# A change to a kernel

A Trainium2 kernel in Tile for eight cores. Each change is traced through the code before it is run; then its result is given, and at the end why.

## The inputs

From the reference program:

~~~python
D_MODEL = 1024
BATCH = 1
SEQ = 1024
DEPTH = 2
CONV_WIDTH_MIX = D_MODEL // 2
CONV_GROUPS = 8
CONV_K = 3
DIFF_HEADS = 4
DIFF_HEAD_DIM = 64
DIFF_WIDTH = DIFF_HEADS * 2 * DIFF_HEAD_DIM
IN_WIDTH = 3 * CONV_WIDTH_MIX + 3 * DIFF_WIDTH
SPLITS = [CONV_WIDTH_MIX, 2 * CONV_WIDTH_MIX, 3 * CONV_WIDTH_MIX,
          3 * CONV_WIDTH_MIX + DIFF_WIDTH, 3 * CONV_WIDTH_MIX + 2 * DIFF_WIDTH]
Q_BLOCK = 128
ROPE_THETA = 10000.0
SUBLN_EPS = 1e-5
RWKV_HEAD = 64
RWKV_HEADS = D_MODEL // RWKV_HEAD
LORA_DECAY = 64
LORA_AAA = 64
LORA_MV = 32
LORA_GATE = 160
GN_EPS = 64e-5
D_FF = 2816
FFN_CONV_K = 3
DN_ALPHA = (2 * DEPTH) ** 0.25
DN_BETA = (8 * DEPTH) ** -0.25
LN_EPS = 1e-5
N_EVEN = (DEPTH + 1) // 2
N_ODD = DEPTH // 2
kernel_name = 'hybrid_shortconv_diffattn_rwkv7_deepnorm'
~~~

The reference program's inputs, by name, type and shape, before any split over the cores:

~~~text
x: bfloat16 [1, 1024, 1024]
ev_w_in: bfloat16 [1, 1024, 3072]
ev_conv_w: bfloat16 [1, 3, 512]
ev_lam_q1: bfloat16 [1, 64]
ev_lam_k1: bfloat16 [1, 64]
ev_lam_q2: bfloat16 [1, 64]
ev_lam_k2: bfloat16 [1, 64]
ev_subln_g: bfloat16 [1, 128]
ev_w_out: bfloat16 [1, 1024, 1024]
rw_mix: bfloat16 [1, 6, 1024]
rw_w_r: bfloat16 [1, 1024, 1024]
rw_w_k: bfloat16 [1, 1024, 1024]
rw_w_v: bfloat16 [1, 1024, 1024]
rw_w_o: bfloat16 [1, 1024, 1024]
rw_w0: bfloat16 [1, 1024]
rw_w1: bfloat16 [1, 1024, 64]
rw_w2: bfloat16 [1, 64, 1024]
rw_a0: bfloat16 [1, 1024]
rw_a1: bfloat16 [1, 1024, 64]
rw_a2: bfloat16 [1, 64, 1024]
rw_g1: bfloat16 [1, 1024, 160]
rw_g2: bfloat16 [1, 160, 1024]
rw_k_k: bfloat16 [1, 1024]
rw_k_a: bfloat16 [1, 1024]
rw_r_k: bfloat16 [1, 16, 64]
rw_gn_g: bfloat16 [1, 1024]
rw_gn_b: bfloat16 [1, 1024]
rw_v0: bfloat16 [0, 1024]
rw_v1: bfloat16 [0, 1024, 32]
rw_v2: bfloat16 [0, 32, 1024]
ffn_w_up: bfloat16 [2, 1024, 5632]
ffn_conv_w: bfloat16 [2, 3, 5632]
ffn_conv_b: bfloat16 [2, 5632]
ffn_w_down: bfloat16 [2, 2816, 1024]
ln1_g: bfloat16 [2, 1024]
ln1_b: bfloat16 [2, 1024]
ln2_g: bfloat16 [2, 1024]
ln2_b: bfloat16 [2, 1024]
~~~

## The kernel

This version passes the check below. Parts that the changes do not touch are left out, as marked.

~~~python
import numpy as np
import ml_dtypes
from concourse import mybir
import concourse.bass as bass
BF = mybir.dt.bfloat16
F32 = mybir.dt.float32
AF = mybir.ActivationFunctionType
OP = mybir.AluOpType
AX = mybir.AxisListType
ALPHA = 4.0 ** 0.25
G8 = [list(range(8))]
T0 = 8
# ... lines 13 to 20 left out
def _const_table():
    i = np.arange(128)
    cols = {}
# ... lines 24 to 52 left out
def _rope():
    inv = 1.0 / (10000.0 ** (np.arange(0, 64, 2, dtype=np.float32) / 64.0))
# ... lines 55 to 61 left out
    k.tc, k.nc, k.ins, k.outs = tc, nc, ins, outs
# ... lines 63 to 65 left out
def bank(k, pool, dt=F32, tag="b"):
    return pool.tile([128, 512 if dt == F32 else 1024], dt, name="bk_" + tag, tag=tag)
def alltoall(k, dst, src, stream):
    tc = k.tc
    with tc.collective(replica_groups=G8, shared_outs=[dst], sems=1, stream=stream) as cc:
        (r,) = cc.sems
        inc = cc.remote_dma_broadcast_einops(dst, src, remote_sem=r, rearrange="R p S f -> S p R f")
        cc.wait_inc(r, inc, acquire=[dst])
def allgather_xT(k, xT, xTl, stream):
    tc = k.tc
    dst = xT[:, :, T0:T0 + 1024].rearrange("p k (r t) -> p k r t", r=8)
    with tc.collective(replica_groups=G8, shared_outs=[dst], sems=1, stream=stream) as cc:
        (r,) = cc.sems
        inc = cc.remote_dma_broadcast_einops(dst, xTl, remote_sem=r, repeat="R p k t -> S p k R t")
# ... lines 80 to 82 left out
def body(k):
    tc, nc, ins, cp, wp = k.tc, k.nc, k.ins, k.cp, k.wp
# ... lines 85 to 101 left out
    k.half = cp.tile([128, 1], F32, name="half")
# ... lines 103 to 109 left out
    ffn(k, 1, k.xT, final=True)
    with tc.sbuf_pool(name="fin", bufs=1) as fp:
        fin = fp.tile([128, 8, 1024], BF, name="fin")
        with tc.collective(replica_groups=G8, shared_outs=[fin[:]], sems=1, stream="fin") as cc:
            (r,) = cc.sems
            inc = cc.remote_dma_broadcast_einops(fin[:], k.xres[:], remote_sem=r, repeat="R p f -> S p R f")
            cc.wait_inc(r, inc, acquire=[fin[:]])
        nc.sync.dma_start(out=k.outs[0][0].rearrange("(r p) d -> p r d", p=128), in_=fin[:])
def load_common(k, lp, pid):
    nc, ins, cp, wp, tc = k.nc, k.ins, k.cp, k.wp, k.tc
# ... lines 120 to 133 left out
def prep_common(k):
# ... lines 135 to 142 left out
        nc.tensor.transpose(pp[0:CW[j], j * 16:j * 16 + 16], k.prow[:, j * 128:j * 128 + CW[j]], k.c["ident"][0:16, 0:16])
    nc.tensor.transpose(pp[:, 64:72], k.vrow[:], k.c["ident"][0:8, 0:8])
# ... lines 145 to 151 left out
    k.b20 = cp.tile([128, 1], F32, name="b20")
    nc.vector.memset(k.b20[:], 0.5 * 20 * float(np.log(2.0)))
def load_wup(k, l):
    nc, ins, wp, pid = k.nc, k.ins, k.wp, k.pid
# ... lines 156 to 159 left out
def load_wdn(k, l, pool, xT):
    nc, ins = k.nc, k.ins
# ... lines 162 to 176 left out
def layer0_mixer(k, lp, pid):
    tc, nc, ins, cp, wp = k.tc, k.nc, k.ins, k.cp, k.wp
    ident = k.c["ident"]
    xtok = []
    for i in range(4):
        t = lp.tile([128, 2, 1024], BF, name=f"xtok{i}", tag="t4k", bufs=4)
        nc.sync.dma_start(out=t[:], in_=ins["x"][0, i * 256:(i + 1) * 256, :].rearrange("(a p) d -> p a d", p=128))
        xtok += [t[:, 0, :], t[:, 1, :]]
    w = lp.tile([128, 8, 448], BF, name="w_in")
    wi = ins["ev_w_in"][0].rearrange("(p k) c -> p k c", k=8)
# ... lines 187 to 193 left out
    nc.sync.dma_start(out=cwr[:], in_=ins["ev_conv_w"][0][:, bass.ds(pid * 64, 64)])
    lamv = lp.tile([128, 4, 64], BF, name="lamv")
    for i, n in enumerate(("ev_lam_q1", "ev_lam_k1", "ev_lam_q2", "ev_lam_k2")):
        nc.sync.dma_start(out=lamv[:, i, :], in_=ins[n][0:1, :].broadcast_to([128, 64]))
    subg16 = lp.tile([128, 1], BF, name="subg16")
    nc.sync.dma_start(out=subg16[:], in_=ins["ev_subln_g"][0].rearrange("(p o) -> p o", o=1))
# ... lines 200 to 204 left out
    nc.vector.tensor_scalar(out=subg[:], in0=subg16[:], scalar1=0.8, scalar2=None, op0=OP.mult)
# ... lines 206 to 209 left out
    nc.vector.tensor_reduce(out=lsum[:], in_=lpr[:], axis=AX.X, op=OP.add)
    lexp = lp.tile([128, 2], F32, name="lexp")
    nc.scalar.activation(out=lexp[:], in_=lsum[:], func=AF.Exp)
    nlam = lp.tile([128, 1], F32, name="nlam")
    nc.vector.scalar_tensor_tensor(out=nlam[:], in0=lexp[:, 1:2], scalar=-0.2, in1=lexp[:, 0:1], op0=OP.add, op1=OP.subtract)
    xT = new_xT(k, "xTx")
    with tc.psum_pool(name="psA", bufs=3) as pA, tc.psum_pool(name="psB", bufs=3) as pB:
        for i in range(8):
            p = bank(k, pB, BF)
            for kk in range(8):
                nc.tensor.transpose(p[:, kk * 128:(kk + 1) * 128], xtok[i][:, kk::8], ident)
            src = p[:].rearrange("p (k t) -> p k t", k=8)
            for q in range(2):
                dst = xT[q][:, :, T0 + i * 128:T0 + (i + 1) * 128]
                if i % 2:
                    nc.scalar.copy(out=dst, in_=src[:, 4 * q:4 * q + 4])
                else:
                    nc.vector.tensor_copy(out=dst, in_=src[:, 4 * q:4 * q + 4])
        cwp = bank(k, k.ps1, BF)
        nc.tensor.transpose(cwp[0:64, 0:3], cwr[:], ident[0:3, 0:3])
        cwc = lp.tile([64, 3], F32, name="cwc")
        nc.vector.tensor_copy(out=cwc[:], in_=cwp[0:64, 0:3])
        def proj(ps, c0, m, h):
            for kk in range(8):
                nc.tensor.matmul(ps[0:m, :], lhsT=w[:, kk, c0:c0 + m],
                                 rhs=xT[kk // 4][:, kk % 4, T0 + h * 512:T0 + h * 512 + 512], start=kk == 0, stop=kk == 7)
        qk = lp.tile([128, 1024], BF, name="qk")
        t1 = lp.tile([128, 1024], F32, name="t1", tag="t4k", bufs=4)
        t2 = lp.tile([128, 1024], F32, name="t2", tag="t4k", bufs=4)
        qT = lp.tile([64, 1024], BF, name="qT")
        kT = lp.tile([64, 1024], BF, name="kT")
        for h in range(2):
            s = slice(h * 512, h * 512 + 512)
            p = bank(k, pA)
            proj(p, 192, 128, h)
            nc.scalar.copy(out=qk[:, s], in_=p[:])
            nc.vector.tensor_mul(out=t1[:, s], in0=p[:], in1=rope[:, 0, s])
            p2 = bank(k, pA)
            nc.tensor.matmul(p2[:], lhsT=k.c["perm"], rhs=qk[:, s], start=True, stop=True)
            nc.vector.tensor_mul(out=t2[:, s], in0=p2[:], in1=rope[:, 1, s])
# ... lines 250 to 252 left out
        for g in range(2):
            p = bank(k, pB)
            for i in range(4):
                for kk in range(8):
                    nc.tensor.matmul(p[:, i * 128:(i + 1) * 128],
                                     lhsT=xT[kk // 4][:, kk % 4, T0 + (g * 4 + i) * 128:T0 + (g * 4 + i + 1) * 128],
                                     rhs=w[:, kk, 320:448], start=kk == 0, stop=kk == 7)
            nc.scalar.copy(out=V[:, g * 4:g * 4 + 4, :].rearrange("p a b -> p (a b)"), in_=p[:])
# ... lines 261 to 263 left out
        for h in range(2):
            s = slice(h * 512, h * 512 + 512)
            p = bank(k, pA)
            proj(p, 0, 128, h)
            nc.scalar.copy(out=gb[:, s], in_=p[0:64, :])
            nc.scalar.copy(out=gc[:, s], in_=p[64:128, :])
            p = bank(k, pA)
            proj(p, 128, 64, h)
# ... lines 272 to 275 left out
        nc.vector.tensor_scalar(out=c1[:], in0=u[:], scalar1=cwc[:, 2:3], scalar2=None, op0=OP.mult)
        nc.vector.scalar_tensor_tensor(out=c1[:, 1:], in0=u[:, :1023], scalar=cwc[:, 1:2], in1=c1[:, 1:], op0=OP.mult, op1=OP.add)
        nc.vector.scalar_tensor_tensor(out=c1[:, 2:], in0=u[:, :1022], scalar=cwc[:, 0:1], in1=c1[:, 2:], op0=OP.mult, op1=OP.add)
        nc.vector.tensor_mul(out=yaf, in0=c1[:], in1=gb[:])
        ya_r = lp.tile([64, 8, 128], BF, name="ya_r")
        alltoall(k, ya_r[:], ya[:], "c0")
    osend = lp.tile([128, 8, 128], F32, name="osend")
    o_r = lp.tile([128, 8, 128], F32, name="o_r")
    with tc.psum_pool(name="psS", bufs=2) as pS, tc.psum_pool(name="psT", bufs=2) as pT, tc.sbuf_pool(name="att", bufs=2) as at:
        for i in range(8):
            n = (i + 1) * 128
            S = pS.tile([128, 1024], F32, name="S")
            for c0 in range(0, n, 512):
                c1_ = min(c0 + 512, n)
                last = c1_ == n
                nc.tensor.matmul(S[:, c0:c1_], lhsT=qT[:, i * 128:(i + 1) * 128], rhs=kT[:, c0:c1_], start=True, stop=not last)
                if last:
                    nc.tensor.matmul(S[:, n - 128:n], lhsT=ident, rhs=k.c["causal"], start=False, stop=True)
            nm = at.tile([128, 1], F32, name="nm")
            nc.vector.tensor_reduce(out=nm[:], in_=S[:, 0:n], axis=AX.X, op=OP.max)
            nc.vector.tensor_scalar(out=nm[:], in0=nm[:], scalar1=-0.125, scalar2=None, op0=OP.mult)
            P = lp.tile([128, 1024], BF, name="P", tag="P", bufs=3)
            rs = at.tile([128, 1], F32, name="rs")
            nc.scalar.activation(out=P[:, 0:n], in_=S[:, 0:n], func=AF.Exp, bias=nm[:], scale=0.125, accum_out=rs[:])
            tp = bank(k, pT, BF)
            for j in range(i + 1):
                nc.tensor.transpose(tp[:, j * 128:(j + 1) * 128], P[:, j * 128:(j + 1) * 128], ident)
            PT = lp.tile([128, 1024], BF, name="PT", tag="PT", bufs=3)
            nc.vector.tensor_copy(out=PT[:, 0:n], in_=tp[:, 0:n])
            rr = at.tile([128, 1], F32, name="rr")
            nc.vector.reciprocal(out=rr[:], in_=rs[:])
            po = bank(k, k.ps1)
            for j in range(i + 1):
                nc.tensor.matmul(po[:, 0:128], lhsT=PT[:, j * 128:(j + 1) * 128], rhs=V[:, j, :], start=j == 0, stop=j == i)
            nc.scalar.activation(out=osend[:, i, :], in_=po[:, 0:128], func=AF.Copy, scale=rr[:])
        alltoall(k, o_r[:], osend[:], "a0")
        prep_common(k)
    with tc.psum_pool(name="psO", bufs=1) as pO, tc.psum_pool(name="psX", bufs=1) as pX:
        y = [pO.tile([128, 512], F32, name=f"y{h}") for h in range(2)]
# ... lines 315 to 318 left out
        nc.vector.scalar_tensor_tensor(out=oc[:], in0=o_r[:, 1::2, :], scalar=nlam[:], in1=o_r[:, 0::2, :], op0=OP.mult, op1=OP.add)
# ... lines 320 to 322 left out
        nc.vector.tensor_reduce(out=ss[:], in_=osq[:], axis=AX.X, op=OP.add)
        nc.vector.tensor_scalar(out=ss[:], in0=ss[:], scalar1=1.0 / 128, scalar2=1e-5, op0=OP.mult, op1=OP.add)
        rstd = lp.tile([128, 4], F32, name="orstd")
        nc.gpsimd.tensor_tensor(out=rstd[:], in0=ss[:], in1=k.half[:].broadcast_to([128, 4]), op=OP.pow)
        ob = lp.tile([128, 4, 128], BF, name="ob")
        nc.vector.tensor_mul(out=ob[:], in0=oc[:], in1=rstd[:].unsqueeze(2).broadcast_to([128, 4, 128]))
        tp = bank(k, k.ps1, BF)
        for h in range(4):
            nc.tensor.transpose(tp[:, h * 128:(h + 1) * 128], ob[:, h, :], ident)
        yb = lp.tile([128, 4, 128], BF, name="yb")
        nc.vector.tensor_scalar(out=yb[:].rearrange("p a b -> p (a b)"), in0=tp[:, 0:512], scalar1=subg[:], scalar2=None, op0=OP.mult)
# ... lines 334 to 336 left out
        layer_norm(k, y, 0, pX)
def layer_norm(k, y, s, pX, final=False):
    tc, nc = k.tc, k.nc
    lngb = k.lngb[s]
    z = k.ap.tile([128, 1024], F32, name="z", tag="z")
    st = k.ap.tile([128, 2, 6], F32, name="st", tag="st")
    mv = k.ap.tile([128, 2], F32, name="mv", tag="mv")
    for h in range(2):
        sl = slice(h * 512, h * 512 + 512)
        nc.vector.scalar_tensor_tensor(out=z[:, sl], in0=k.xres[:, sl], scalar=ALPHA, in1=y[h][:], op0=OP.mult, op1=OP.add)
        nc.vector.bn_stats(out=st[:, h, :], in_=z[:, sl])
    nc.vector.bn_aggr(out=mv[:], in_=st[:].rearrange("p a b -> p (a b)"))
    rs = k.ap.tile([128, 1], F32, name="lnrs", tag="lnrs")
    nc.vector.tensor_scalar(out=rs[:], in0=mv[:, 1:2], scalar1=1e-5, scalar2=None, op0=OP.add)
    nc.gpsimd.tensor_tensor(out=rs[:], in0=rs[:], in1=k.half[:], op=OP.pow)
    if not final:
        nmr = k.ap.tile([128, 1], F32, name="nmr", tag="nmr")
        nc.vector.tensor_scalar(out=nmr[:], in0=mv[:, 0:1], scalar1=rs[:], scalar2=-1.0, op0=OP.mult, op1=OP.mult)
        zv = z[:].rearrange("p (a k) -> p k a", k=8)
        xn = [k.ap.tile([128, 4, 128], BF, name=f"xn{q}", tag=f"xn{q}") for q in range(2)]
        nc.vector.tensor_scalar(out=xn[0][:], in0=zv[:, 0:4], scalar1=mv[:, 0:1], scalar2=rs[:], op0=OP.subtract, op1=OP.mult)
        nc.scalar.activation(out=xn[1][:], in_=zv[:, 4:8], func=AF.Identity, bias=nmr[:], scale=rs[:])
        xT = new_xT(k, f"xT{s + 1}_")
        xTl = [k.ap.tile([128, 4, 128], BF, name=f"xTl{q}", tag=f"xTl{q}") for q in range(2)]
        for q in range(2):
            for e in range(2):
                tp = bank(k, pX, BF, tag=f"t{q}{e}")
                for i in range(2):
                    nc.tensor.transpose(tp[:, i * 128:(i + 1) * 128], xn[q][:, 2 * e + i, :], k.c["ident"])
                for i in range(2):
                    src = tp[:, i * 128:(i + 1) * 128]
                    kk = 4 * q + 2 * e + i
                    g, b = k.lngT[:, s % 2, s // 2, kk:kk + 1], k.lnbT[:, s % 2, s // 2, kk:kk + 1]
                    if e:
                        nc.scalar.activation(out=xTl[q][:, 2 * e + i, :], in_=src, func=AF.Identity, bias=b, scale=g)
                    else:
                        nc.vector.tensor_scalar(out=xTl[q][:, 2 * e + i, :], in0=src, scalar1=g, scalar2=b, op0=OP.mult, op1=OP.add)
            allgather_xT(k, xT[q], xTl[q][:], f"x{s}{q}")
        k.xT, k.xTl = xT, xTl
    xr = k.ap.tile([128, 1024], BF, name=f"xres{s + 1}", tag="xres", bufs=2)
    if final:
        nc.vector.scalar_tensor_tensor(out=z[:], in0=z[:], scalar=mv[:, 0:1], in1=lngb[:, 0, :], op0=OP.subtract, op1=OP.mult)
        nc.vector.scalar_tensor_tensor(out=xr[:], in0=z[:], scalar=rs[:], in1=lngb[:, 1, :], op0=OP.mult, op1=OP.add)
    else:
        nc.vector.scalar_tensor_tensor(out=z[:], in0=z[:], scalar=mv[:, 0:1], in1=lngb[:, 0, :], op0=OP.subtract, op1=OP.mult)
        nc.vector.scalar_tensor_tensor(out=xr[:], in0=z[:], scalar=rs[:], in1=lngb[:, 1, :], op0=OP.mult, op1=OP.add)
    k.xres = xr
def ffn(k, l, xT, final=False):
    tc, nc = k.tc, k.nc
    acts = []
    with tc.sbuf_pool(name=f"wd{l}", bufs=1) as wd, tc.sbuf_pool(name=f"ffn{l}", bufs=2) as fp:
      wdn = load_wdn(k, l, wd, xT)
      with tc.psum_pool(name=f"psF{l}", bufs=3) as pF:
        hps = {}
        def up(j, g, q):
            if q == 0:
                hps[j, g] = pF.tile([128, 1024], F32, name="hp")
            for h in range(2):
                for kk in range(4):
                    nc.tensor.matmul(hps[j, g][0:CW[j], h * 512:h * 512 + 512], lhsT=k.wup[:, 4 * q + kk, g, j * 128:j * 128 + CW[j]],
                                     rhs=xT[q][:, kk, T0 + h * 512:T0 + h * 512 + 512], start=q == 0 and kk == 0, stop=q == 1 and kk == 3)
        for jg in ((0, 0), (0, 1), (1, 0)):
            up(*jg, 0)
        for j in range(3):
            cw = CW[j]
            branch = []
            for g in range(2):
# ... lines 404 to 411 left out
                for h in range(2):
                    s = slice(h * 512, h * 512 + 512)
                    nc.scalar.activation(out=acc[0:cw, s], in_=p[0:cw, s], func=AF.Identity, bias=w(3), scale=w(2))
                    a = max(h * 512, 1)
                    e = h * 512 + 512
                    nc.vector.scalar_tensor_tensor(out=acc[0:cw, a:e], in0=p[0:cw, a - 1:e - 1], scalar=w(1), in1=acc[0:cw, a:e], op0=OP.mult, op1=OP.add)
                    if h == 0:
                        nc.vector.tensor_copy(out=res[0:cw, 0:2], in_=acc[0:cw, 0:2])
                    a = max(h * 512, 2)
                    nc.vector.scalar_tensor_tensor(out=res[0:cw, a:e], in0=p[0:cw, a - 2:e - 2], scalar=w(0), in1=acc[0:cw, a:e], op0=OP.mult, op1=OP.add)
                branch.append(res)
            act = fp.tile([128, 8, 128], BF, name="act", tag="actj", bufs=3)
            af = act[:].rearrange("p a b -> p (a b)")
            for h in range(2):
                s = slice(h * 512, h * 512 + 512)
                sl = fp.tile([128, 512], BF, name="sl", tag="sl")
                nc.scalar.activation(out=sl[0:cw, :], in_=branch[0][0:cw, s], func=AF.Silu)
                nc.vector.tensor_mul(out=af[0:cw, s], in0=sl[0:cw, :], in1=branch[1][0:cw, s])
            ar = fp.tile([128, 8, 128], BF, name="ar", tag="arj", bufs=3)
            alltoall(k, ar[0:cw], act[0:cw], f"f{l}{j}")
            acts.append(ar)
      if l == 0:
          k.wo1 = k.wp.tile([128, 8, 1024], BF, name="wo1", tag="wo")
          nc.sync.dma_start(out=k.wo1[:], in_=k.ins["rw_w_o"][0].rearrange("(r p) c -> p r c", p=128))
          load_wup(k, 1)
          k.lngb += [load_lngb(k, 2)]
      else:
          k.lngb += [load_lngb(k, 3)]
      y = [bank(k, k.ps1) for h in range(2)]
      for j in range(3):
          for r in range(8):
              for h in range(2):
                  nc.tensor.matmul(y[h][:], lhsT=acts[j][0:CW[j], r, :], rhs=wdn[j][0:CW[j], r, h * 512:h * 512 + 512],
                                   start=j == 0 and r == 0, stop=j == 2 and r == 7)
      with_ps(k, y, l, final)
def with_ps(k, y, l, final):
    tc = k.tc
    with tc.psum_pool(name=f"psL{l}", bufs=1) as pX:
        layer_norm(k, y, l * 2 + 1, pX, final)
def load_l1(k):
    nc, ins, cp, wp = k.nc, k.ins, k.cp, k.wp
    mixT = cp.tile([128, 6, 8], BF, name="mixT")
    nc.sync.dma_start(out=mixT[:], in_=ins["rw_mix"][0].rearrange("i (p k) -> p i k", k=8))
    k.rkv = []
    for n, m in (("rw_w_r", 0), ("rw_w_k", 2), ("rw_w_v", 3)):
        wa = wp.tile([128, 8, 128], BF, name=n + "a")
        wb = wp.tile([128, 8, 128], BF, name=n + "b")
        nc.sync.dma_start(out=wa[:], in_=ins[n][0].rearrange("(p k) c -> p k c", k=8))
        nc.gpsimd.tensor_mul(out=wb[:], in0=wa[:], in1=mixT[:, m, :].unsqueeze(2).broadcast_to([128, 8, 128]))
        nc.gpsimd.tensor_sub(out=wa[:], in0=wa[:], in1=wb[:])
        k.rkv.append((wa, wb))
    la = wp.tile([128, 8, 288], BF, name="lora_a")
    lb = wp.tile([128, 8, 288], BF, name="lora_b")
    for n, m, o, wd in (("rw_w1", 1, 0, 64), ("rw_a1", 4, 64, 64), ("rw_g1", 5, 128, 160)):
        nc.sync.dma_start(out=la[:, :, o:o + wd], in_=ins[n][0].rearrange("(p k) c -> p k c", k=8))
        nc.gpsimd.tensor_mul(out=lb[:, :, o:o + wd], in0=la[:, :, o:o + wd], in1=mixT[:, m, :].unsqueeze(2).broadcast_to([128, 8, wd]))
    nc.gpsimd.tensor_sub(out=la[:], in0=la[:], in1=lb[:])
    k.la, k.lb = la, lb
    k.wa2 = wp.tile([128, 128], BF, name="wa2")
    nc.sync.dma_start(out=k.wa2[0:64, :], in_=ins["rw_w2"][0])
    nc.sync.dma_start(out=k.wa2[64:128, :], in_=ins["rw_a2"][0])
    k.g2 = wp.tile([128, 2, 128], BF, name="g2w")
    nc.sync.dma_start(out=k.g2[:, 0, :], in_=ins["rw_g2"][0, 0:128])
    nc.sync.dma_start(out=k.g2[0:32, 1, :], in_=ins["rw_g2"][0, 128:160])
    k.vrow = cp.tile([8, 128], BF, name="vrow")
    nc.vector.memset(k.vrow[:], 0.0)
    for i, n in enumerate(("rw_w0", "rw_a0", "rw_k_k", "rw_k_a", "rw_gn_g", "rw_gn_b")):
        nc.sync.dma_start(out=k.vrow[i:i + 1, :], in_=ins[n][0:1, :])
    nc.sync.dma_start(out=k.vrow[6:7, :], in_=ins["rw_r_k"][0].rearrange("h n -> (h n)").unsqueeze(0))
def lora_local(k, lp):
    tc, nc = k.tc, k.nc
    ls4 = lp.tile([128, 4, 128], BF, name="ls4")
    ls2 = lp.tile([32, 2, 128], BF, name="ls2")
    with tc.psum_pool(name="psLo", bufs=1) as pL:
        p4 = pL.tile([128, 512], F32, name="p4")
        p2 = pL.tile([128, 512], F32, name="p2")
        for i, w in enumerate((k.la, k.lb)):
            for c in range(3):
                m = 128 if c < 2 else 32
                o = p4[:, (2 * i + c) * 128:(2 * i + c + 1) * 128] if c < 2 else p2[0:32, i * 128:(i + 1) * 128]
                for kk in range(8):
                    nc.tensor.matmul(o, lhsT=w[:, kk, c * 128:c * 128 + m], rhs=k.xTl[kk // 4][:, kk % 4, :], start=kk == 0, stop=kk == 7)
        nc.scalar.copy(out=ls4[:].rearrange("p a b -> p (a b)"), in_=p4[:])
        nc.scalar.copy(out=ls2[:].rearrange("p a b -> p (a b)"), in_=p2[0:32, 0:256])
    k.lr4 = lp.tile([128, 4, T0 + 1024], BF, name="lr4")
    k.lr2 = lp.tile([32, 2, T0 + 1024], BF, name="lr2")
    nc.gpsimd.memset(k.lr4[:, :, 0:T0], 0.0)
    nc.gpsimd.memset(k.lr2[:, :, 0:T0], 0.0)
# ... lines 500 to 617 stand in the diff
            def turn(x, out, neg=False):
                p = pW.tile([128, CG, 64], BF, name="pt", tag="b")
                for j in range(CG):
                    for h in HS:
                        nc.tensor.transpose(p[h, j, :], x[h, cols(j)], c["ident"][h, h])
                if neg:
# ... lines 624 to 721 stand in the diff
~~~

## The check

Each version is built for the chip and then run in the instruction-level simulator with its race detector on. The run must end, and the outputs must be finite and agree with the reference within bounds. A version can fail by a data race, a semaphore race, a deadlock, NaN or inf, wrong values, a read of memory that it has not written, or a refusal by the build. The simulator fills memory that was never written with NaN and refuses most reads of bytes that still belong to an earlier tile. Tile gives a tile its slot at its first write; tiles of one tag take their slots in the order in which the code first writes them, while other ready work may be reordered; a deadlock over slots is found when the kernel is built. The race detector takes semaphore waits and drains, with what follows from them, as order. Queue order serves between TensorE's matmuls and transposes, except in the row-tile case below; on another engine it does not order a compute instruction's write after an earlier compute instruction's read, whatever the distance. It also counts as data races, when nothing orders them, two engines on one PSUM bank and 32-partition quadrant, reads included; two matmuls from different row tiles of one tiling mode into one bank and quadrant; and two Pool instructions in which different Q7 cores both read or both write the same 16 partitions, the cores being counted from each operand's start partition. A wait on an engine's compute instruction covers its earlier compute instructions. Most reads of SBUF or PSUM bytes last written under another tensor's name are refused, padding included.

## Change 1, to the kernel above

~~~diff
--- before.py
+++ after.py
@@ -500,118 +500,134 @@
     allgather_xT(k, k.lr4, ls4[:], "lo4")
     allgather_xT(k, k.lr2, ls2[:], "lo2")
 def layer1_mixer(k, lp):
-    tc, nc, ins = k.tc, k.nc, k.ins
-    ident, v_ = k.c["ident"], k.v
+    tc, nc = k.tc, k.nc
+    v_ = k.v
     lora_local(k, lp)
     xT = k.xT
     for q in range(2):
         nc.vector.memset(xT[q][:, :, 0:T0], 0.0)
-    T = lambda n, dt=BF, w=1024, tag=None: lp.tile([128, w], dt, name=n, tag=tag or n)
-    r, k0, v = T("r"), T("k0"), T("v")
-    kkn, sq = T("kkn"), T("sq")
-    sig, cs = T("sig", F32), T("cs", F32)
-    a, g = T("a"), T("g")
-    hwa, hg = T("hwa"), T("hg")
-    hg2 = lp.tile([32, 1024], BF, name="hg2")
     C0 = float(np.exp(-0.5))
-    P, Pi, Pp = T("P"), T("Pi"), T("Pp")
-    inv, ssm = T("inv"), T("ssm", F32)
-    PC = lp.tile([128, 16], F32, name="PC")
-    wo1 = k.wo1
-    with tc.psum_pool(name="psP", bufs=6) as pP:
+    HS = (slice(0, 64), slice(64, 128))
+    SL = (slice(0, 512), slice(512, 1024))
+    CG = 8
+    c = k.c
+    full = lambda n, dt=BF, tag=None: lp.tile([128, 1024], dt, name=n, tag=tag or n)
+    half = lambda n, dt=BF, tag=None, bufs=2: lp.tile([128, 512], dt, name=n, tag=tag or n, bufs=bufs)
+    zs = lp.tile([128, 8, 128], BF, name="zs")
+    zr = lp.tile([128, 8, 128], BF, name="zr")
+    zsf = zs[:].rearrange("p a b -> p (a b)")
+    brk = lp.tile([128, 128], BF, name="brk")
+    nc.vector.tensor_scalar(out=brk[:], in0=c["bones"], scalar1=v_["rk"], scalar2=None, op0=OP.mult)
+    st = {}
+    with tc.psum_pool(name="psW", bufs=4) as pW, tc.psum_pool(name="psPo", bufs=2) as pPo:
+        def proj_part(p, w, h, q):
+            for i in range(2):
+                for kk in range(4):
+                    nc.tensor.matmul(p[:], lhsT=w[i][:, 4 * q + kk, :], rhs=xT[q][:, kk, T0 - i + h * 512:T0 - i + h * 512 + 512],
+                                     start=q == 0 and i == 0 and kk == 0, stop=q == 1 and i == 1 and kk == 3)
+        def evac_k(p, h):
+            kkn, k0, sq = half("kkn"), half("k0"), half("sq")
+            ssm = half("ssm", F32)
+            nc.scalar.activation(out=sq[:], in_=p[:], func=AF.Square, scale=v_["kk"])
+            nc.vector.tensor_copy(out=k0[:], in_=p[:])
+            nc.scalar.activation(out=kkn[:], in_=p[:], func=AF.Copy, scale=v_["nkk"])
+            p2 = bank(k, pW)
+            nc.tensor.matmul(p2[:], lhsT=c["bones"], rhs=sq[:], start=True, stop=True)
+            nc.vector.tensor_scalar(out=ssm[:], in0=p2[:], scalar1=1e-24, scalar2=None, op0=OP.max)
+            st["kkn", h], st["k0", h], st["ssm", h] = kkn, k0, ssm
+        def evac(p, n, h):
+            t = half(n)
+            nc.scalar.copy(out=t[:], in_=p[:])
+            st[n, h] = t
         def proj(w, h):
-            p = bank(k, pP)
-            wa, wb = w
-            for kk in range(8):
-                nc.tensor.matmul(p[:], lhsT=wa[:, kk, :], rhs=xT[kk // 4][:, kk % 4, T0 + h * 512:T0 + h * 512 + 512], start=kk == 0, stop=False)
-            for kk in range(8):
-                nc.tensor.matmul(p[:], lhsT=wb[:, kk, :], rhs=xT[kk // 4][:, kk % 4, T0 - 1 + h * 512:T0 - 1 + h * 512 + 512], start=False, stop=kk == 7)
+            p = bank(k, pW)
+            proj_part(p, w, h, 0)
+            proj_part(p, w, h, 1)
             return p
-        for h in range(2):
-            s = slice(h * 512, h * 512 + 512)
-            p = proj(k.rkv[1], h)
-            nc.scalar.activation(out=kkn[:, s], in_=p[:], func=AF.Copy, scale=v_["nkk"])
-            nc.scalar.activation(out=sq[:, s], in_=p[:], func=AF.Square, scale=v_["kk"])
-            nc.vector.tensor_copy(out=k0[:, s], in_=p[:])
-            p = bank(k, pP)
-            nc.tensor.matmul(p[:], lhsT=k.c["bones"], rhs=sq[:, s], start=True, stop=True)
-            nc.vector.tensor_scalar(out=ssm[:, s], in0=p[:], scalar1=1e-24, scalar2=None, op0=OP.max)
-            p = proj(k.rkv[0], h)
-            nc.scalar.copy(out=r[:, s], in_=p[:])
-            p = proj(k.rkv[2], h)
-            nc.scalar.copy(out=v[:, s], in_=p[:])
+        wr, wk, wv = k.rkv
+        first = [bank(k, pW) for _ in range(3)]
+        todo = ((wk, 0), (wk, 1), (wr, 0))
+        for p, (w, h) in zip(first, todo):
+            proj_part(p, w, h, 0)
+        for p, (w, h) in zip(first, todo):
+            proj_part(p, w, h, 1)
+            if w is wk:
+                evac_k(p, h)
+            else:
+                evac(p, "r", h)
         A = lambda t, i, d=0: t[:, i, T0 - d:T0 - d + 1024]
+        hwa, hg = full("hwa"), full("hg")
+        hg2 = lp.tile([32, 1024], BF, name="hg2")
         nc.vector.tensor_add(out=hwa[:], in0=A(k.lr4, 0), in1=A(k.lr4, 2, 1))
         nc.vector.tensor_add(out=hg[:], in0=A(k.lr4, 1), in1=A(k.lr4, 3, 1))
         nc.vector.tensor_add(out=hg2[:], in0=A(k.lr2, 0), in1=A(k.lr2, 1, 1))
+        nc.scalar.activation(out=hg2[:], in_=hg2[:], func=AF.Sigmoid)
+        nc.scalar.activation(out=hg[:], in_=hg[:], func=AF.Sigmoid)
         nc.scalar.activation(out=hwa[0:64, :], in_=hwa[0:64, :], func=AF.Tanh)
-        nc.scalar.activation(out=hg[:], in_=hg[:], func=AF.Sigmoid)
-        nc.scalar.activation(out=hg2[:], in_=hg2[:], func=AF.Sigmoid)
+        evac(proj(wv, 0), "v", 0)
+        sig, a = full("sig", F32), full("a")
         for h in range(2):
-            s = slice(h * 512, h * 512 + 512)
-            p = bank(k, pP)
+            s = SL[h]
+            p = bank(k, pW)
             nc.tensor.matmul(p[:], lhsT=k.wa2[0:64, :], rhs=hwa[0:64, s], start=True, stop=True)
             nc.scalar.activation(out=sig[:, s], in_=p[:], func=AF.Sigmoid, bias=v_["w0"])
-            p = bank(k, pP)
+            p = bank(k, pW)
             nc.tensor.matmul(p[:], lhsT=k.wa2[64:128, :], rhs=hwa[64:128, s], start=True, stop=True)
             nc.scalar.activation(out=a[:, s], in_=p[:], func=AF.Sigmoid, bias=v_["a0"])
-            p = bank(k, pP)
-            nc.tensor.matmul(p[:], lhsT=k.g2[:, 0, :], rhs=hg[:, s], start=True, stop=False)
-            nc.tensor.matmul(p[:], lhsT=k.g2[0:32, 1, :], rhs=hg2[:, s], start=False, stop=True)
-            nc.scalar.copy(out=g[:, s], in_=p[:])
-        nc.vector.tensor_tensor_scan(out=cs[:], data0=k.c["reset"], data1=sig[:], initial=0.0, op0=OP.mult, op1=OP.add)
-        nc.vector.tensor_sub(out=sig[:], in0=cs[:], in1=sig[:])
-        nc.scalar.activation(out=ssm[:], in_=ssm[:], func=AF.Ln, scale=float(2 ** 20))
-        nc.scalar.activation(out=inv[:], in_=ssm[:], func=AF.Exp, scale=-0.5, bias=k.b20[:])
-        nc.scalar.activation(out=P[:], in_=cs[:], func=AF.Exp, scale=-C0)
-        nc.scalar.activation(out=Pi[:], in_=cs[:], func=AF.Exp, scale=C0)
-        nc.scalar.activation(out=Pp[:], in_=sig[:], func=AF.Exp, scale=-C0)
-        nc.scalar.activation(out=PC[:], in_=cs[:, 63::64], func=AF.Exp, scale=-C0)
-        kf, at, bt, kt, rt, rk, bv = T("kf"), T("at"), T("bt"), T("kt"), T("rt"), T("rk"), T("bv")
-        nc.vector.tensor_mul(out=kkn[:], in0=kkn[:], in1=inv[:])
-        nc.vector.tensor_mul(out=at[:], in0=kkn[:], in1=Pp[:])
-        nc.vector.tensor_mul(out=bt[:], in0=kkn[:], in1=Pi[:])
-        nc.vector.tensor_mul(out=bt[:], in0=bt[:], in1=a[:])
-        nc.vector.tensor_scalar(out=kf[:], in0=a[:], scalar1=v_["ka"], scalar2=v_["1mka"], op0=OP.mult, op1=OP.add)
-        nc.vector.tensor_mul(out=kf[:], in0=kf[:], in1=k0[:])
-        nc.vector.tensor_mul(out=kt[:], in0=kf[:], in1=Pi[:])
-        nc.vector.tensor_mul(out=rt[:], in0=r[:], in1=P[:])
-        nc.vector.scalar_tensor_tensor(out=rk[:], in0=r[:], scalar=v_["rk"], in1=kf[:], op0=OP.mult, op1=OP.mult)
+        g = full("g", tag="hwa")
         for h in range(2):
-            s = slice(h * 512, h * 512 + 512)
-            p = bank(k, pP)
-            nc.tensor.matmul(p[:], lhsT=k.c["bones"], rhs=rk[:, s], start=True, stop=True)
-            nc.vector.tensor_mul(out=bv[:, s], in0=p[:], in1=v[:, s])
-    zs = lp.tile([128, 8, 128], BF, name="zs")
-    zr = lp.tile([128, 8, 128], BF, name="zr")
-    wkv(k, lp, at, bt, kt, rt, v, PC, g, bv, zs)
-    alltoall(k, zr[:], zs[:], "z1")
-    with tc.psum_pool(name="psO1", bufs=1) as pO, tc.psum_pool(name="psX1", bufs=1) as pX:
-        y = [pO.tile([128, 512], F32, name=f"y1{h}") for h in range(2)]
-        for rr in range(8):
+            nc.scalar.activation(out=st["ssm", h][:], in_=st["ssm", h][:], func=AF.Ln, scale=float(2 ** 20))
+        def rest():
+            p = proj(wr, 1)
+            evac(p, "r", 1)
+            yield
+            p = proj(wv, 1)
+            evac(p, "v", 1)
+            yield
             for h in range(2):
-                nc.tensor.matmul(y[h][:], lhsT=zr[:, rr, :], rhs=wo1[:, rr, h * 512:h * 512 + 512], start=rr == 0, stop=rr == 7)
-        layer_norm(k, y, 2, pX)
-def wkv(k, lp, at, bt, kt, rt, v, PC, g, bv, zs):
-    tc, nc, c = k.tc, k.nc, k.c
-    NG, CG = 2, 8
-    HS = (slice(0, 64), slice(64, 128))
-    mask = lambda n: c[n].unsqueeze(1).broadcast_to([128, CG, 64])
-    zsf = zs[:].rearrange("p a b -> p (a b)")
-    S = lp.tile([128, 64], BF, name="S0", tag="S", bufs=3)
-    nc.vector.memset(S[:], 0.0)
-    with tc.psum_pool(name="psW", bufs=6) as pW:
-        def bankW():
-            return pW.tile([128, CG, 64], F32, name="pw", tag="b")
+                p = bank(k, pW)
+                nc.tensor.matmul(p[:], lhsT=k.g2[:, 0, :], rhs=hg[:, SL[h]], start=True, stop=False)
+                nc.tensor.matmul(p[:], lhsT=k.g2[0:32, 1, :], rhs=hg2[:, SL[h]], start=False, stop=True)
+                nc.scalar.copy(out=g[:, SL[h]], in_=p[:])
+                yield
         def mm(out, lhsT, rhs, start=True, stop=True):
             for h in HS:
                 nc.tensor.matmul(out[h], lhsT=lhsT[h], rhs=rhs[h], start=start, stop=stop)
-        def st(n, w=64):
-            return lp.tile([128, CG, w], BF, name=n, tag="w_" + n, bufs=2)
-        for gi in range(NG):
-            cols = lambda j: slice(gi * 512 + j * 64, gi * 512 + (j + 1) * 64)
+        def wt(n, w=64, bufs=2):
+            return lp.tile([128, CG, w], BF, name=n, tag="w_" + n, bufs=bufs)
+        mask = lambda n: c[n].unsqueeze(1).broadcast_to([128, CG, 64])
+        cols = lambda j: slice(j * 64, (j + 1) * 64)
+        S0 = lp.tile([128, 64], BF, name="S0", tag="S", bufs=3)
+        nc.vector.memset(S0[:], 0.0)
+        st["S"], st["next"] = S0, 0
+        def stream(gi):
+            s = SL[gi]
+            kkn, k0, ssm, r, v = (st[n, gi] for n in ("kkn", "k0", "ssm", "r", "v"))
+            cs = half("cs", F32)
+            nc.vector.tensor_tensor_scan(out=cs[:], data0=c["reset"][:, 0:512], data1=sig[:, s], initial=0.0, op0=OP.mult, op1=OP.add)
+            inv, P, Pi, Pp = half("inv"), half("P"), half("Pi"), half("Pp")
+            nc.scalar.activation(out=inv[:], in_=ssm[:], func=AF.Exp, scale=-0.5, bias=k.b20[:])
+            nc.vector.tensor_sub(out=sig[:, s], in0=cs[:], in1=sig[:, s])
+            yield
+            nc.scalar.activation(out=Pi[:], in_=cs[:], func=AF.Exp, scale=C0)
+            nc.scalar.activation(out=Pp[:], in_=sig[:, s], func=AF.Exp, scale=-C0)
+            at, bt, kt, rt, kf, rkf, bv = (half(n) for n in ("at", "bt", "kt", "rt", "kf", "rkf", "bv"))
+            nc.vector.tensor_mul(out=kkn[:], in0=kkn[:], in1=inv[:])
+            nc.vector.tensor_scalar(out=kf[:], in0=a[:, s], scalar1=v_["ka"], scalar2=v_["1mka"], op0=OP.mult, op1=OP.add)
+            nc.vector.tensor_mul(out=bt[:], in0=kkn[:], in1=a[:, s])
+            nc.vector.tensor_mul(out=kf[:], in0=kf[:], in1=k0[:])
+            yield
+            nc.scalar.activation(out=P[:], in_=cs[:], func=AF.Exp, scale=-C0)
+            PC = lp.tile([128, CG], F32, name="PC", tag="PC", bufs=2)
+            nc.scalar.activation(out=PC[:], in_=cs[:, 63::64], func=AF.Exp, scale=-C0)
+            nc.vector.tensor_mul(out=bt[:], in0=bt[:], in1=Pi[:])
+            nc.vector.tensor_mul(out=at[:], in0=kkn[:], in1=Pp[:])
+            nc.vector.tensor_mul(out=kt[:], in0=kf[:], in1=Pi[:])
+            nc.vector.tensor_mul(out=rt[:], in0=r[:], in1=P[:])
+            nc.gpsimd.tensor_mul(out=rkf[:], in0=r[:], in1=kf[:])
+            yield
             def prod(lt, rt_):
-                p = bankW()
+                p = pW.tile([128, CG, 64], F32, name="pw", tag="b")
                 for j in range(CG):
                     mm(p[:, j, :], lt[:, cols(j)], rt_[:, cols(j)])
                 return p
@@ -624,98 +640,143 @@
                     nc.scalar.activation(out=out, in_=p[:], func=AF.Copy, scale=-1.0)
                 else:
                     nc.scalar.copy(out=out, in_=p[:])
-            X, XT, AT = st("X"), st("XT"), st("AT")
+            def each(lt, rt_, w=64):
+                p = pW.tile([128, CG, w], F32, name="pw", tag="b")
+                for j in range(CG):
+                    mm(p[:, j, :], lt[:, j, :], rt_[:, j, :])
+                return p
+            X, XT, AT = wt(f"X{gi}"), wt(f"XT{gi}"), wt("AT")
             p = prod(bt, at)
-            nc.vector.tensor_copy(out=AT[:], in_=p[:])
-            nc.vector.tensor_mul(out=XT[:], in0=AT[:], in1=mask("nM0T"))
-            nc.vector.tensor_add(out=XT[:], in0=XT[:], in1=mask("eye64"))
+            nc.scalar.copy(out=AT[:], in_=p[:])
             p = prod(at, bt)
             nc.vector.tensor_mul(out=X[:], in0=p[:], in1=mask("nM0"))
+            nc.vector.tensor_mul(out=XT[:], in0=AT[:], in1=mask("nM0T"))
             nc.vector.tensor_add(out=X[:], in0=X[:], in1=mask("eye64"))
-            AKT, RBT, RKT = st("AKT"), st("RBT"), st("RKT")
-            p = prod(kt, at)
-            nc.vector.tensor_mul(out=AKT[:], in0=p[:], in1=mask("sT"))
-            p = prod(bt, rt)
-            nc.vector.tensor_mul(out=RBT[:], in0=p[:], in1=mask("niT"))
-            p = prod(kt, rt)
-            nc.vector.tensor_mul(out=RKT[:], in0=p[:], in1=mask("iT"))
-            R, Bt, Kt, Vt = st("R", 128), st("Bt"), st("Kt"), st("Vt")
-            turn(at, R[:, :, 0:64])
-            turn(bt, Bt[:], neg=True)
-            turn(kt, Kt[:])
-            turn(v, Vt[:])
-            p = bankW()
-            for j in range(CG):
-                mm(p[:, j, :], AKT[:, j, :], Vt[:, j, :])
-            nc.scalar.copy(out=R[:, :, 64:128], in_=p[:])
+            nc.vector.tensor_add(out=XT[:], in0=XT[:], in1=mask("eye64"))
+            def level_mask(l):
+                t = lp.tile([128, CG, 64], BF, name="Am", tag=f"Am{gi}", bufs=2)
+                nc.gpsimd.tensor_mul(out=t[:], in0=AT[:], in1=mask(f"nM{l}T"))
+                return t
+            Am = [level_mask(1)]
+            yield
+            AKT, RBT, RKT = wt("AKT"), wt("RBT"), wt("RKT")
+            R, Bt, Kt, Vt = wt("R", 128), wt("Bt"), wt("Kt"), wt("Vt")
+            def side():
+                p = prod(kt, at)
+                nc.vector.tensor_mul(out=AKT[:], in0=p[:], in1=mask("sT"))
+                turn(v, Vt[:])
+                yield
+                p = each(AKT, Vt)
+                nc.scalar.copy(out=R[:, :, 64:128], in_=p[:])
+                turn(at, R[:, :, 0:64])
+                yield
+                p = prod(bt, rt)
+                nc.vector.tensor_mul(out=RBT[:], in0=p[:], in1=mask("niT"))
+                turn(bt, Bt[:], neg=True)
+                yield
+                p = prod(kt, rt)
+                nc.vector.tensor_mul(out=RKT[:], in0=p[:], in1=mask("iT"))
+                turn(kt, Kt[:])
+                yield
+                p = bank(k, pW)
+                nc.tensor.matmul(p[:], lhsT=brk[:], rhs=rkf[:], start=True, stop=True)
+                nc.vector.tensor_mul(out=bv[:], in0=p[:], in1=v[:])
+                yield
+            sd = side()
             for l in range(1, 6):
-                Am = st("Am")
-                nc.vector.tensor_mul(out=Am[:], in0=AT[:], in1=mask(f"nM{l}T"))
-                p = bankW()
-                for j in range(CG):
-                    mm(p[:, j, :], Am[:, j, :], X[:, j, :])
-                Y = st("Y")
+                if l < 5:
+                    Am.append(level_mask(l + 1))
+                p = each(Am[l - 1], X)
+                Y = wt("Y")
                 nc.scalar.copy(out=Y[:], in_=p[:])
-                p = bankW()
-                for j in range(CG):
-                    mm(p[:, j, :], Y[:, j, :], XT[:, j, :])
+                next(sd, None)
+                yield
+                XTn = wt(f"XT{gi}")
+                p = each(Y, XT)
                 if l < 5:
-                    p2 = bankW()
-                    for j in range(CG):
-                        mm(p2[:, j, :], XT[:, j, :], Y[:, j, :])
-                    Xn = st("X")
+                    p2 = each(XT, Y)
+                    Xn = wt(f"X{gi}")
                     nc.vector.tensor_add(out=Xn[:], in0=p2[:], in1=X[:])
                     X = Xn
-                XTn = st("XT")
                 nc.vector.tensor_add(out=XTn[:], in0=p[:], in1=XT[:])
                 XT = XTn
-            W = st("W", 128)
+                yield
+            W = wt("W", 128)
             for q in range(2):
                 p = pW.tile([128, 4, 128], F32, name="pw2", tag="b")
                 for j in range(4):
                     mm(p[:, j, :], XT[:, q * 4 + j, :], R[:, q * 4 + j, :])
                 nc.scalar.copy(out=W[:, q * 4:q * 4 + 4, :], in_=p[:])
-            G, Q = st("G"), st("Q")
-            p = bankW()
-            for j in range(CG):
-                mm(p[:, j, :], W[:, j, 0:64], Bt[:, j, :])
+            yield
+            G, Q = wt("G"), wt("Q")
+            p = each(W[:, :, 0:64], Bt)
             nc.vector.tensor_add(out=G[:], in0=p[:], in1=mask("eye64"))
-            p = bankW()
-            for j in range(CG):
-                mm(p[:, j, :], W[:, j, 0:64], RBT[:, j, :])
-            nc.vector.tensor_add(out=Q[:], in0=p[:], in1=rt[:, gi * 512:gi * 512 + 512].rearrange("p (a b) -> p a b", b=64))
-            po = bankW()
-            for j in range(CG):
-                mm(po[:, j, :], RBT[:, j, :], W[:, j, 64:128], True, False)
-                mm(po[:, j, :], RKT[:, j, :], Vt[:, j, :], False, False)
-                mm(po[:, j, :], Q[:, j, :], S[:], False, True)
-                if gi * CG + j < 15:
-                    ps = k.ps1.tile([128, 64], F32, name="pS", tag="b")
-                    mm(ps[:], Bt[:, j, :], W[:, j, 64:128], True, False)
-                    mm(ps[:], Kt[:, j, :], Vt[:, j, :], False, False)
-                    mm(ps[:], G[:, j, :], S[:], False, True)
-                    S = lp.tile([128, 64], BF, name="S", tag="S", bufs=3)
-                    nc.vector.tensor_scalar(out=S[:], in0=ps[:], scalar1=PC[:, gi * CG + j:gi * CG + j + 1], scalar2=None, op0=OP.mult)
-            m = lp.tile([128, CG], F32, name="gnm", tag="gnm", bufs=2)
-            nc.vector.tensor_reduce(out=m[:], in_=po[:], axis=AX.X, op=OP.add)
-            nc.vector.tensor_scalar(out=m[:], in0=m[:], scalar1=1.0 / 64, scalar2=None, op0=OP.mult)
-            d = lp.tile([128, CG, 64], F32, name="gnd", tag="gnd", bufs=2)
-            bc = lambda t: t[:].unsqueeze(2).broadcast_to([128, CG, 64])
-            nc.vector.tensor_sub(out=d[:], in0=po[:], in1=bc(m))
-            d2 = lp.tile([128, CG, 64], F32, name="gnd2", tag="gnd2", bufs=1)
-            nc.scalar.activation(out=d2[:], in_=d[:], func=AF.Square)
-            q_ = lp.tile([128, CG], F32, name="gnq", tag="gnq", bufs=2)
-            nc.vector.tensor_reduce(out=q_[:], in_=d2[:], axis=AX.X, op=OP.add)
-            nc.vector.tensor_scalar(out=q_[:], in0=q_[:], scalar1=1.0 / 64, scalar2=64e-5, op0=OP.mult, op1=OP.add)
-            nc.gpsimd.tensor_tensor(out=q_[:], in0=q_[:], in1=k.half[:].broadcast_to([128, CG]), op=OP.pow)
-            on = st("on")
-            nc.vector.tensor_mul(out=on[:], in0=d[:], in1=bc(q_))
-            p = pW.tile([128, CG, 64], BF, name="pt2", tag="b")
-            for j in range(CG):
-                for h in HS:
-                    nc.tensor.transpose(p[h, j, :], on[h, j, :], c["ident"][h, h])
-            sl = slice(gi * 512, gi * 512 + 512)
-            og = lp.tile([128, 512], BF, name="og", tag="og", bufs=2)
-            nc.scalar.activation(out=og[:], in_=p[:].rearrange("p a b -> p (a b)"), func=AF.Identity, bias=k.v["gnb"], scale=k.v["gng"])
-            nc.vector.tensor_add(out=og[:], in0=og[:], in1=bv[:, sl])
-            nc.vector.tensor_mul(out=zsf[:, sl], in0=og[:], in1=g[:, sl])
+            p = each(W[:, :, 0:64], RBT)
+            nc.vector.tensor_add(out=Q[:], in0=p[:], in1=rt[:].rearrange("p (a b) -> p a b", b=64))
+            yield
+            while st["next"] < gi * CG:
+                yield
+            for u in range(2):
+                po = pPo.tile([128, 4, 64], F32, name="po")
+                for jj in range(4):
+                    j = u * 4 + jj
+                    S = st["S"]
+                    st["next"] += 1
+                    if gi * CG + j < 15:
+                        ps = k.ps1.tile([128, 64], F32, name="pS", tag="b")
+                        mm(ps[:], Bt[:, j, :], W[:, j, 64:128], True, False)
+                        mm(ps[:], Kt[:, j, :], Vt[:, j, :], False, False)
+                        mm(ps[:], G[:, j, :], S[:], False, True)
+                        Sn = lp.tile([128, 64], BF, name="S", tag="S", bufs=3)
+                        nc.vector.tensor_scalar(out=Sn[:], in0=ps[:], scalar1=PC[:, j:j + 1], scalar2=None, op0=OP.mult)
+                        st["S"] = Sn
+                    mm(po[:, jj, :], RBT[:, j, :], W[:, j, 64:128], True, False)
+                    mm(po[:, jj, :], RKT[:, j, :], Vt[:, j, :], False, False)
+                    mm(po[:, jj, :], Q[:, j, :], S[:], False, True)
+                    yield
+                small = lambda n: lp.tile([128, 4], F32, name=n, tag=n, bufs=2)
+                m, q_ = small("gnm"), small("gnq")
+                nc.vector.tensor_reduce(out=m[:], in_=po[:], axis=AX.X, op=OP.add)
+                nc.vector.tensor_scalar(out=m[:], in0=m[:], scalar1=1.0 / 64, scalar2=None, op0=OP.mult)
+                d = lp.tile([128, 4, 64], F32, name="gnd", tag="gnd", bufs=2)
+                bc = lambda t: t[:].unsqueeze(2).broadcast_to([128, 4, 64])
+                nc.vector.tensor_sub(out=d[:], in0=po[:], in1=bc(m))
+                d2 = lp.tile([128, 4, 64], F32, name="gnd2", tag="gnd2", bufs=2)
+                nc.scalar.activation(out=d2[:], in_=d[:], func=AF.Square)
+                yield
+                nc.vector.tensor_reduce(out=q_[:], in_=d2[:], axis=AX.X, op=OP.add)
+                nc.vector.tensor_scalar(out=q_[:], in0=q_[:], scalar1=1.0 / 64, scalar2=64e-5, op0=OP.mult, op1=OP.add)
+                nc.gpsimd.tensor_tensor(out=q_[:], in0=q_[:], in1=k.half[:].broadcast_to([128, 4]), op=OP.pow)
+                on = lp.tile([128, 4, 64], BF, name="on", tag="on", bufs=2)
+                nc.vector.tensor_mul(out=on[:], in0=d[:], in1=bc(q_))
+                yield
+                p = pW.tile([128, 4, 64], BF, name="pt2", tag="b")
+                for jj in range(4):
+                    for h in HS:
+                        nc.tensor.transpose(p[h, jj, :], on[h, jj, :], c["ident"][h, h])
+                hs = slice(u * 256, u * 256 + 256)
+                gs = slice(gi * 512 + u * 256, gi * 512 + u * 256 + 256)
+                og = lp.tile([128, 256], BF, name="og", tag="og", bufs=2)
+                nc.scalar.activation(out=og[:], in_=p[:].rearrange("p a b -> p (a b)"), func=AF.Identity, bias=v_["gnb"], scale=v_["gng"])
+                nc.vector.tensor_add(out=og[:], in0=og[:], in1=bv[:, hs])
+                nc.vector.tensor_mul(out=zsf[:, gs], in0=og[:], in1=g[:, gs])
+                yield
+        g0, rs_ = stream(0), rest()
+        for _ in range(3):
+            next(g0)
+            next(rs_, None)
+        for _ in rs_:
+            next(g0, None)
+        g1 = stream(1)
+        live = [g0, g1]
+        while live:
+            for x in list(live):
+                if next(x, "end") == "end":
+                    live.remove(x)
+    alltoall(k, zr[:], zs[:], "z1")
+    with tc.psum_pool(name="psO1", bufs=1) as pO, tc.psum_pool(name="psX1", bufs=1) as pX:
+        y = [pO.tile([128, 512], F32, name=f"y1{h}") for h in range(2)]
+        for h in range(2):
+            for rr in range(8):
+                nc.tensor.matmul(y[h][:], lhsT=zr[:, rr, :], rhs=k.wo1[:, rr, h * 512:h * 512 + 512], start=rr == 0, stop=rr == 7)
+        layer_norm(k, y, 2, pX)
~~~

### Trace

1. The hunks in order.
   - Header: `T` gives way to `full` (1024 wide) and `half` (512 wide, `bufs=2`); `brk` is new.
   - Projection: `psW` of 4 banks and `psPo` of 2 replace `psP` of 6; `proj_part` splits each projection by `q`, and three banks are open at once.
   - LoRA: the three activations move; `g` shares tag `hwa`.
   - `rest()` holds the late projections and `g`; `stream(gi)` is a generator per half sequence, with `cols` now local.
   - Inversion: tags `X{gi}`, `XT{gi}`, `Am{gi}`, masks on GpSimd, and a nested `side()`.
   - Recurrence: `st["S"]` and `st["next"]` carry state, `po` is [128,4,64], and the group norm runs per four chunks.
   - Driver: interleaves g0, `rest` and g1; the output matmul swaps its loops.

2. PSUM banks. Layer 0 opens psA 3 and psB 3 beside `k.ps1`, and `ffn` opens three two-bank tiles beside it, so `k.ps1` holds at most two banks. The new total is 4 + 2 + at most 2, which is 8. A `po` of 4·64·4 = 1024 bytes pads to one bank; `pw2`, 4·128·4 = 2048 bytes, fills exactly one.

3. Can the open projections starve `psW`? `first` takes slots 0, 1, 2. `evac_k` for (wk,0) takes slot 3 for `p2` while banks 1 and 2 remain open. For (wk,1) the next `p2` needs slot 0, whose three readers (Square, copy, Copy) stand earlier in the code. (wr,0) is then evacuated. No first write depends on a later reader, so this closes.

4. Do the three interleaved groups clear each other's bits? `start=q == 0 and i == 0 and kk == 0` fires once per bank and the last of the 16 matmuls stops it. The Trainium skill's PSUM page limits the clear to the bank and quadrants written, and these are three different banks. Inside `po`, jj runs start, middle, stop before jj+1 starts; a later start clears bits and not the finished data. The `ps` matmuls between them go to `k.ps1`.

5. Row tiles. `mm` sends partitions 0-63 to out partitions 0-63 and 64-127 to 64-127, hence distinct quadrants. The two `wa2` matmuls, rows 0-63 and 64-127, each have their own tile; a reused bank waits for its ScalarE reader.

6. Generator order. The driver does g0, rest, three times; rest has then yielded after r1, v1 and g half 0. The `for _ in rs_` loop gets g half 1, steps g0 a fourth time, then exhausts rest. `stream(1)`'s body first runs after that, so `st["r",1]` and `st["v",1]` exist. `st["r",0]`, `st["v",0]` and both halves of kkn, k0 and ssm exist before g0's first step.

7. Does `g` overwrite `hwa` early? Its first write is `nc.scalar.copy(out=g[:, SL[h]], in_=p[:])` in rest's third segment. The last readers of `hwa` are the `wa2` matmuls of h=1, written earlier in the code, so the slot wait refers backwards. Both halves of `g` are written before the final multiply.

8. Slots of the inversion. X0: at l=1 `Xn` takes the second slot; at l=2 the third tile needs the first X, read by `each(Am[0], X)` and by the l=1 add, both past. The middle and last trips behave alike, with no `Xn` at l=5. `Am`: level 3 is written at l=2 and needs level 1's slot, read by the matmul at l=1; level 5, at l=4, needs level 3's, read at l=3.

9. Could the shared tag `w_Y` lock? Each stream writes Y in one segment and consumes it in its next, so at most one is live per stream and two slots serve. At most two `psW` tiles, `p` and `p2`, are held inside one segment and none across a yield. AT, AKT, RBT, RKT, R, Bt, Kt, Vt, W, G and Q are written once per stream, with two slots each.

10. Does `side()` finish in time? It has five segments and `next(sd, None)` runs for l = 1 to 5. In order they write AKT and Vt; both halves of R; RBT and Bt; RKT and Kt; bv. W reads R only after the loop, so every byte of R is written. Segment 2 reads AKT and Vt from segment 1.

11. State handoff. For g0, j=7 raises `st["next"]` to 8 and sets `st["S"]` in the same segment, so g1 leaves its `while` with chunk 8's state. At g1 j=7 the test is 15 < 15, false, and the final state is not needed. Tag S has three slots; each S is read only in its own segment by G and Q matmuls. `po`: g1's first needs g0's first, whose last reader is the `tensor_sub`; g1's second needs g0's second, whose readers precede it by the rotation.

12. Group-norm tags of two slots: g0's second and g1's first may overlap, two live; g1's second comes after g0's second in code. `pt2`, `on`, `d`, `d2`, `og` are written whole before they are read.

13. Values. `cs` per half restarts at a multiple of 64, where `initial=0.0` agrees with the reset. `cs[:, 63::64]` gives 8 columns, matching PC. `brk` scales row p of `bones` by rk, so `brk`ᵀ·(r·kf) equals the former bones·(rk·r·kf). `bt` is kkn·a·Pi, reordered only. `zsf` slices 0, 256, 512, 768 cover 1024 columns.

14. Legality. GpSimd gets `rkf` and `Am`, all SBUF operands starting at partition 0, so each Q7 core keeps its own partitions. PSUM sources go to VectorE and ScalarE with one PSUM input each. `turn` slices half tiles with local `cols`, at most 448:512.

15. In-place `sig[:, s]`: the scan reads it, the subtraction rewrites it, Pp's Exp reads it; each half is disjoint and Tile orders these accesses.

16. Space. Old lp tiles: about 54 KiB of wide tiles, 36 of `w_`, 8 of norm, 4 of zs/zr. New: about 52, 40, 6, 4. The growth is near nothing; the pool's own line is left out.

17. Weighing. The riskiest new access is the interleaved reuse of shared tags (`w_Y`, `psW`, `S`, `po`); step 9's segment rule and step 11's `st["next"]` gate close it. No fault survives, so the forecast is a pass, with residual doubt over slot scheduling.

Verdict before the run: it passes the check (chance of passing: 87 in 100).

### Result

The version passed the check.

## Why change 1 passed

A near version deadlocked:

~~~text
concourse.bass_interp.DeadlockException: Deadlock detected!
Tile Am4_1777 (needed by I-1778, InstTensorTensor from kernel.py::658) is waiting for a slot of tag 'w_Am4' of pool 'l1a' (bufs=1); all of that tag's slots are held by Am4_1503.
Tile Am5_1779 (needed by I-1780, InstTensorTensor from kernel.py::658) is waiting for a slot of tag 'w_Am5' of pool 'l1a' (bufs=1); all of that tag's slots are held by Am5_1505.
Tile XT_1898 (needed by I-1935, InstTensorTensor from kernel.py::698) is waiting for a slot of tag 'w_XT' of pool 'l1a' (bufs=2); all of that tag's slots are held by XT_1691, XT_1730.
[cut]
~~~

From that version to this one (the hunks that bear on the fault; 6 others are left out):

~~~diff
--- before.py
+++ after.py
@@ -645,5 +646,5 @@
                     mm(p[:, j, :], lt[:, j, :], rt_[:, j, :])
                 return p
-            X, XT, AT = wt("X"), wt("XT"), wt("AT")
+            X, XT, AT = wt(f"X{gi}"), wt(f"XT{gi}"), wt("AT")
             p = prod(bt, at)
             nc.scalar.copy(out=AT[:], in_=p[:])
@@ -653,9 +654,9 @@
             nc.vector.tensor_add(out=X[:], in0=X[:], in1=mask("eye64"))
             nc.vector.tensor_add(out=XT[:], in0=XT[:], in1=mask("eye64"))
-            Am = []
-            for l in range(1, 6):
-                t = wt(f"Am{l}", bufs=1)
+            def level_mask(l):
+                t = lp.tile([128, CG, 64], BF, name="Am", tag=f"Am{gi}", bufs=2)
                 nc.gpsimd.tensor_mul(out=t[:], in0=AT[:], in1=mask(f"nM{l}T"))
-                Am.append(t)
+                return t
+            Am = [level_mask(1)]
             yield
             AKT, RBT, RKT = wt("AKT"), wt("RBT"), wt("RKT")
@@ -684,4 +685,6 @@
             sd = side()
             for l in range(1, 6):
+                if l < 5:
+                    Am.append(level_mask(l + 1))
                 p = each(Am[l - 1], X)
                 Y = wt("Y")
@@ -689,9 +692,9 @@
                 next(sd, None)
                 yield
-                XTn = wt("XT")
+                XTn = wt(f"XT{gi}")
                 p = each(Y, XT)
                 if l < 5:
                     p2 = each(XT, Y)
-                    Xn = wt("X")
+                    Xn = wt(f"X{gi}")
                     nc.vector.tensor_add(out=Xn[:], in0=p2[:], in1=X[:])
                     X = Xn
~~~

The easiest place to break is two interleaved generators rotating tiles through small tags. Each inversion level of a stream holds the old `XT` while `nc.vector.tensor_add(out=XTn[:], in0=p[:], in1=XT[:])` writes the new one, so a stream needs two slots at that add.

The near version used `wt("XT")`, two slots for both streams. By the instruction numbering, recounted along the printed driver's order, `XT_1691` is stream 0's level-2 result, `XT_1730` stream 1's first tile and `XT_1898` stream 0's level-3 result. `XT_1691` cannot be freed before the add that writes `XT_1898`. `XT_1730` cannot be freed before stream 1's level-1 add, which needs a slot of the same tag, later in order. That closes a cycle; the build stopped and nothing reached a chip.

The mask waits in the message hang on cycles of this kind and do not close one of their own: `Am1` to `Am5` had one slot each, shared by both streams, and each stream wrote all five in one segment. Stream 1's `Am4` waited for stream 0's, read only at level 4, behind stream 0's level-3 `X`, which was blocked in the same way: `wt("X")` too had two slots for both streams.

Here `wt(f"XT{gi}")`, `wt(f"X{gi}")` and `tag=f"Am{gi}"` give each stream two slots. `Am.append(level_mask(l + 1))` writes one level ahead, so a reused slot's readers always stand earlier in the same stream. The rule comes from the check's text on slots and from the message.

The trace in hindsight. The forecast was right. Step 8 decided it: it traced `X0` and `Am` through two slots and found every reader already past. It never followed `XT`, the tag in the message's third line; "behave alike" covers it only by analogy, though the same count holds. Step 17's riskiest list names `w_Y`, `psW`, `S` and `po`, not the per-stream tags that the near version lacked. Step 11's gate, `while st["next"] < gi * CG`, holds by recount: stream 0 raises the count to 8 and sets the state in one segment, and is stepped first. Step 2's limit on `k.ps1` is inferred and step 16's pool line is left out; the pass settles that both fitted in the build and simulator.

To carry over. When two generators are interleaved over shared pool tags, count per tag the tiles each stream holds while writing its next one, and check that every reused slot's last reader stands earlier in the combined code order.
